# A change to a kernel

A Trainium2 kernel in raw Bass. Each change is traced through the code before it is run; then its result is given, and at the end why.

## The inputs

From the reference program:

~~~python
D_MODEL = 1024
BATCH = 1
SEQ = 1024
DEPTH = 1
DEC_BATCH = 8
DEC_SEQ = 1
PAST_LEN = 4096
PAGE_SIZE = 128
MLA_HEADS = 8
MLA_NOPE = 64
MLA_ROPE = 32
MLA_VDIM = 64
MLA_Q_RANK = 256
MLA_KV_RANK = 128
MLA_SCALE = (MLA_NOPE + MLA_ROPE) ** -0.5
ROPE_THETA = 10000.0
Q_BLOCK = 128
GLA_HEADS = 4
GLA_DK = 64
GLA_DV = 128
GLA_GATE_RANK = 16
GLA_TAU = 16.0
GLA_CHUNK = 64
MLA_WIDTH = MLA_HEADS * MLA_VDIM
GLA_WIDTH = GLA_HEADS * GLA_DV
MIX_WIDTH = MLA_WIDTH + GLA_WIDTH
IN_SPLITS = (MLA_Q_RANK, MLA_KV_RANK, MLA_ROPE, MLA_WIDTH, GLA_HEADS * GLA_DK, GLA_HEADS * GLA_DK, GLA_WIDTH, GLA_GATE_RANK, GLA_WIDTH)
IN_WIDTH = MLA_Q_RANK + MLA_KV_RANK + MLA_ROPE + MLA_WIDTH + 2 * GLA_HEADS * GLA_DK + GLA_WIDTH + GLA_GATE_RANK + GLA_WIDTH
DEEPNORM_ALPHA = (2 * DEPTH) ** 0.25
DEEPNORM_BETA = (8 * DEPTH) ** -0.25
NORM_EPS = 1e-6
kernel_name = "hybrid_mla_gla_deepnorm_adaln_step"
F32 = jnp.float32
~~~

The reference program's inputs, by name, type and shape:

~~~text
x_prompt: float32 [1, 1024, 1024]
x_sample: float32 [8, 1, 1024]
cache_kv_latent: float32 [1, 320, 128, 128]
cache_k_rope: float32 [1, 320, 128, 32]
state_gla: float32 [1, 8, 4, 64, 128]
page_table: int32 [8, 32]
c_prompt: float32 [1, 1024]
c_sample: float32 [8, 1024]
w_ada: float32 [1, 1024, 3072]
b_ada: float32 [1, 3072]
w_in: float32 [1, 1024, 2480]
q_norm_g: float32 [1, 256]
w_uq: float32 [1, 256, 768]
kv_norm_g: float32 [1, 128]
w_uk: float32 [1, 128, 8, 64]
w_uv: float32 [1, 128, 8, 64]
w_gate_up: float32 [1, 16, 256]
b_gate: float32 [1, 256]
gla_norm_g: float32 [1, 4, 128]
w_out: float32 [1, 1024, 1024]
ln_g: float32 [1, 1024]
ln_b: float32 [1, 1024]
~~~

## The kernel

This version passes the check below. Parts that the changes do not touch are left out, as marked.

~~~python
from contextlib import ExitStack
import numpy as np
import concourse.bass as bass
from concourse import mybir
F32 = mybir.dt.float32
F32R = mybir.dt.float32r
I32 = mybir.dt.int32
U8 = mybir.dt.uint8
ALU = mybir.AluOpType
ACT = mybir.ActivationFunctionType
AX_X = mybir.AxisListType.X
P = 128
D = 1024
SEQ = 1024
NB = 8
PAST, PAGE = 4096, 128
H, NOPE, ROPE, VD = 8, 64, 32, 64
QK = NOPE + ROPE
QR, KVR = 256, 128
GH, DK, DV, GR = 4, 64, 128, 16
W_CQ, W_CKV, W_KR, W_GM, W_GQ, W_GK, W_GV, W_GL, W_GG, W_END = (
    int(v) for v in np.cumsum([0, QR, KVR, ROPE, H * VD, GH * DK, GH * DK, GH * DV, GR, GH * DV]))
EPS = 1e-6
ALPHA = 2.0 ** 0.25
MLA_SCALE = float(QK) ** -0.5
GLA_SCALE = float(DK) ** -0.5
TAU = 16.0
T = SEQ // P
KT = D // P
EDGES = (0, 448, 956, 1462, W_GG, W_GG + 256, W_END)
NCH = len(EDGES) - 1
HALF = SEQ // 2
LEVELS = 7
WIDE = 2
ROWS = 16
SUBS = PAGE // ROWS
PAGES = P // SUBS
HALVES = PAST // (P * ROWS)
NSTEPS = NB * HALVES
UNITS = 5
# ... lines 41 to 44 left out
def shape_constants():
    r = np.arange(P)
    c = {}
    c["ident"] = np.eye(P, dtype=np.float32)
# ... lines 49 to 65 left out
    pos = np.concatenate([np.arange(SEQ), np.full(P, PAST)]).astype(np.float32)
# ... lines 67 to 83 left out
    c["pick"] = g1
# ... lines 85 to 92 left out
def hybrid_step(nc, a, o):
    with ExitStack() as ctx:
        def sb(name, shape, dt=F32):
            return ctx.enter_context(nc.sbuf_tensor("s_" + name, shape, dt))
        def sem(name):
            return ctx.enter_context(nc.semaphore(name))
        def in_turn(*uses):
            views = []
            for name, shape, dt in uses[:-1]:
                with nc.sbuf_tensor("s_" + name, shape, dt) as v:
                    views.append(v)
            return views + [sb(*uses[-1])]
        z_parts, z_r, z = in_turn(("out_parts", [P, KT * D + 4 * KT * P], F32R), ("z_r", [P, T, W_END], F32R),
                                  ("z", [P, T, W_END], F32))
        x_buf, h_b, w_out_lo, kt_buf = in_turn(("x", [P, KT * SEQ], F32), ("h_b", [P, 2, KT, HALF], F32R),
                                               ("w_out_lo", [P, KT, D], F32R), ("kt", [P, H * SEQ], F32))
        h_a, act_parts, act_buf = in_turn(("h_a", [P, 2, KT, HALF], F32R), ("act_parts", [P, KT * SEQ], F32R),
                                          ("mixT", [P, KT, SEQ], F32))
# ... lines 111 to 113 left out
        zs = sb("zs", [NB, W_END])
# ... lines 115 to 118 left out
        ident = sb("ident", [P, P])
        after = sb("after", [P, P])
# ... lines 121 to 133 left out
        F, w_uq = in_turn(("front", [P, 2 * H * QK], F32), ("w_uq", [P, 2, H * QK], F32))
# ... lines 135 to 138 left out
        g_kv = sb("g_kv", [P, KVR])
# ... lines 140 to 146 left out
        banks = ctx.enter_context(nc.psum_tensor("banks", [P, 8, 512], F32))
        taken = [0]
        def carve(n, *dims, rows=P, at=None, region=None):
            region = C if region is None else region
            start = taken[0] if at is None else at
            taken[0] = start + n
            v = region[0:rows, start:start + n]
            if len(dims) > 1:
                names = "abcd"[:len(dims)]
                v = v.rearrange(f"p ({' '.join(names)}) -> p {' '.join(names)}",
                                **{k: d for k, d in zip(names, dims)})
            return v
        z_flat = z[:].rearrange("p t n -> p (t n)")
        ada_ring = [z_flat[:, 2 * D * k:2 * D * k + 2 * D] for k in range(KT)]
        ada_gate = z[:, :, W_END - D:W_END]
        H0, L0 = EDGES[1], EDGES[1] + HALF
        taken[0] = KT * 2 * D
        c_in = carve(D, rows=9, region=z_flat)
        modA = carve(512, region=z_flat)
        taken[0] = 0
# ... lines 167 to 179 left out
        assert taken[0] <= 2 * H * QK
        sq_junk = carve(QR, at=512, region=F)
        rtmp = carve(T * ROPE, T, ROPE, region=F)
        assert taken[0] <= 512 + 2 * KT * 32 + 2 * KT + 3 * KT * NB
        h_raw = [z[:, k, H0:L0] for k in range(KT)]
        x_s = z[0:NB, T - 1, L0 + EDGES[1]:L0 + EDGES[1] + D]
        assert taken[0] <= 2 * H * QK and KT * 2 * D + D + 512 <= (T - 1) * W_END + L0
        def in_C(at, c, parts):
            w = EDGES[c + 1] - EDGES[c]
            return carve(KT * w, KT, w, at=at, region=C_parts if parts else C)
# ... lines 190 to 196 left out
        taken[0] = 0
# ... lines 198 to 202 left out
        la = [carve(256) for _ in range(2)]
        esuf = carve(256)
        qb = [carve(256) for _ in range(2)]
        kdec = [carve(256) for _ in range(2)]
        dec = [carve(2) for _ in range(2)]
# ... lines 208 to 213 left out
        la_hi, la_lo = ([carve(256, region=C_parts) for _ in range(2)] for _ in range(2))
        after_r = carve(P, region=C_parts)
        S = carve(2 * DV, 2, DV)
        assert taken[0] <= CN, taken[0]
        act_flat = act_buf[:].rearrange("p k s -> p (k s)")
        taken[0] = 0
        sums = carve((LEVELS + 1) * P, region=act_parts)
        sums_raw = carve((LEVELS + 1) * P, at=taken[0], region=act_flat)
        taken[0] -= (LEVELS + 1) * P
        es = carve((LEVELS + 1) * 256, LEVELS + 1, 2, P, region=act_flat)
        kq = [carve(512, region=act_flat) for _ in range(2)]
        assert taken[0] <= 4 * SEQ
        LAT, RO = ROWS * KVR, ROWS * ROPE
        def slab(t):
            return z[:, t, W_GV:W_GV + SEQ]
        q_tok = z[:, 1, W_GV:W_GV + H * QK]
        q_rt = z[:, 1, W_GV + H * QK:W_GV + H * (QK + ROPE)]
        Pm = [slab(3), slab(4), slab(0)]
        PTb = [slab(t).rearrange("p (j s) -> p j s", j=T) for t in (5, 6, 7)]
        MLA_AT = 2 * LAT + 2 * RO
        taken[0] = MLA_AT
        QTb = [z[0:QK, 2, W_GV:W_GV + H * P].rearrange("p (h s) -> p h s", h=H), carve(H * P, H, P, rows=QK)]
# ... lines 236 to 240 left out
        o_new = carve(NB * (KVR + 1), NB, KVR + 1, rows=H)
# ... lines 242 to 251 left out
        assert taken[0] <= CN, taken[0]
        s_kr4 = z[0:NB, 6, W_CKV:W_KR].rearrange("p (a e) -> p a e", a=4)
        s_qz = z[:, 0:2, 0:QR].rearrange("p t (b x) -> p t b x", b=NB)
        s_o4 = z[:, 2:4, 0:QR]
        s_o = z[0:NB, 4:6, 0:QR]
        taken[0] = 0
        sq = carve(H * QK, rows=NB)
        sq_r = carve(H * ROPE, rows=NB)
        sq4 = carve(H * 4 * ROPE, H, 4, ROPE, rows=NB)
        assert taken[0] <= LAT
        state = carve(NB * 2 * DV, NB, 2, DV, at=0)
        taken[0] = LAT
        s_zg = carve(256, rows=NB)
        s_zn = carve(256, rows=NB)
        s_zm = carve(256, rows=NB)
        s_la = carve(256, rows=NB)
        s_gg = carve(512, rows=NB)
        s_junk = carve(512, rows=NB)
        s_gl = s_junk
        assert taken[0] <= 2 * LAT
        s_ss = sb("s_ss", [NB, 8])
        w_ukT = carve(H * P, H, P, rows=NOPE)
        assert taken[0] <= MLA_AT
        s_kz = [carve(2 * 256, 2, 256, at=2 * LAT + 512 * i, rows=NB) for i in range(2)]
        zr = z_flat
# ... lines 277 to 295 stand in the diff
        selw = carve(NB * SPLITS * 32, NB, SPLITS, 32, region=zr)
        assert taken[0] <= W_END + W_GV
        taken[0] = W_END + W_GV + SEQ
        wt = carve(NB * SPLITS, NB, SPLITS, region=zr)
        nmin = carve(NB, region=zr)
        nm_all = carve(NB, region=zr)
        gmin = carve(H, region=zr, rows=NB)
        gbc = carve(P, region=zr, rows=NB)
        rden = carve(2, region=zr)
        o_q = carve(2 * KVR, 2, KVR, region=zr)
        oT_lat = carve(2 * P, 2, P, region=zr)
# ... lines 307 to 312 stand in the diff
        taken[0] = 0
        y_part = carve(D)
        r_t = carve(D)
        y_t = carve(D)
        x_t = carve(D)
        g_ln = carve(D)
        b_ln = carve(D)
        gateP = carve(D)
        gateS = carve(D, rows=NB)
        bst = carve(12)
        bag = carve(2)
        lr = carve(2)
        assert taken[0] <= CN, taken[0]
        const_in = sem("const_in")
        held = sem("held")
        x_in = [sem(f"x_in{i}") for i in range(2)]
        ada_in = [sem(f"ada_in{i}") for i in range(KT)]
        gate_in = sem("gate_in")
        gate_used = sem("gate_used")
        uq_in = sem("uq_in")
        w_in_in = [sem(f"w_in_in{i}") for i in range(NCH)]
        padded = sem("padded")
        masks_ready = sem("masks_ready")
        chain_d = sem("chain_d")
# ... lines 337 to 402 left out
        qt_done = sem("qt_done")
# ... lines 404 to 406 left out
        sc_done = sem("sc_done")
        mx_ready = sem("mx_ready")
        p_ready = sem("p_ready")
        pn_ready = sem("pn_ready")
        pt_done = sem("pt_done")
        pt_copied = sem("pt_copied")
        pv_done = sem("pv_done")
        mixed = sem("mixed")
# ... lines 415 to 418 left out
        PREP = {n: i + 1 for i, n in enumerate((
# ... lines 420 to 424 left out
        MERGE = {n: i + 1 for i, n in enumerate(("min", "gmin", "d", "selw", "half", "oq", "oT"))}
        p_idx = samp("idx")
# ... lines 427 to 443 left out
        f_in = [samp(f"f_in{i}") for i in range(UNITS)]
# ... lines 445 to 473 left out
        N_PAIRS_OF_HEADS = T * H // 2
        def first_step(i):
            return H // 2 * i if i <= PAIRED else PAIRED_STEPS + H * (i - PAIRED)
# ... lines 477 to 489 left out
        assert len(SLOTS) == PIECES
        def pieces_before(i, v):
            return min(PIECES, sum(1 for at in SLOTS if at < (i, v)))
        def piece_at(s):
            i = STEPS[s][0] if s < len(STEPS) else T
            at = (i, s - first_step(i)) if i < T else None
            n = SLOTS.index(at) + 1 if at in SLOTS else 0
# ... lines 497 to 499 left out
        def halves_of(v, s):
            return v.rearrange("p (b two s) -> p b two s", two=2, s=s)
        def keys_then_queries(t, s):
            v = kq[t % 2]
            return bass.AP(v.tensor, v.offset, [v.ap[0], [2 * s, P // s], [256 + s, 2], [1, s]])
        def V(j, h):
            return z[:, j, W_GQ + VD * h:W_GQ + VD * h + VD]
        def gT(i):
            return z[:, i, W_GM:W_GQ].rearrange("p (h s) -> p h s", h=4)
        def score_bank(s):
            return banks[:, 2 * (s % 2):2 * (s % 2) + 2, :].rearrange("p b n -> p (b n)")
        def score_of(s, u):
            return score_bank(s)[:, 512 * u:512 * u + P * (STEPS[s][0] + 1)]
        def weights_of(s, u):
            w = P * (STEPS[s][0] + 1)
            return Pm[s % 3][:, w * u:w * u + w]
        BY_DVE = (0, 3, 6)
        BY_ACT = tuple(k for k in range(KT) if k not in BY_DVE)
        def x_bank(half, k):
            return (k if k < 7 else 1) if half == 0 else 2 + k % 6
        def w_parts_ready(c, k):
            return k + 1 if c == 0 else KT + 2 * (c - 1) + k // 4 + 1
        def brought(eng, half, k):
# ... lines 523 to 528 stand in the diff
            eng.sem_inc(held, 1)
        CONSTS = [
            (ident[:], a["c_ident"]), (after[:], a["c_after"]),
            (future[:], a["c_future"]), (pairs_f, a["c_pairs"]), (rope[:], a["c_rope"]),
            (near[:], a["c_near"]),
            (own[:], a["c_own"]), (own8[:], a["c_own8"]), (sub[:], a["c_sub"]),
            (sel[:], a["c_sel"]),
            (w_uk[:], a["w_uk"].rearrange("r h n -> r (h n)")),
            (w_uv[:], a["w_uv"].rearrange("r h n -> r (h n)")),
            (w_gu[0:GR, :], a["w_gate_up"]), (w_gu[GR:GR + 1, :], a["b_gate"]),
            (gain[:], a["gla_norm_g"].rearrange("h v -> v h")),
            (g_q[:], a["q_norm_g"].to_broadcast([P, QR])),
            (g_kv[:], a["kv_norm_g"].to_broadcast([P, KVR])),
            (b_gt[:], a["b_gate"].to_broadcast([P, GH * DK])),
            (g_gla[:], a["gla_norm_g"].rearrange("h v -> (h v)").unsqueeze(0).to_broadcast([P, GH * DV])),
        ]
        EARLY = [(c_in[0:NB, :], a["c_sample"]), (c_in[NB:NB + 1, :], a["c_prompt"]),
                 (x_s[:], a["x_sample"]), (fold[:], a["c_fold"])]
        for g in range(4):
            EARLY.append((modA[32 * g:32 * g + 32, :], a["b_ada"][:, 512 * g:512 * g + 512].to_broadcast([32, 512])))
        for g in range(2):
            EARLY.append((modB[32 * g:32 * g + 32, :],
                          a["b_ada"][:, 2048 + 512 * g:2560 + 512 * g].to_broadcast([32, 512])))
# ... lines 552 to 558 left out
        def _(sp):
# ... lines 560 to 595 left out
            sp.dma_start(w_uq[:], a["w_uq"].rearrange("(k p) n -> p k n", p=P)).then_inc(uq_in, 16)
# ... lines 597 to 604 left out
            with nc.allow_non_contiguous_dma(reason="page numbers"):
                tab = a["page_table"].rearrange("b (c g) -> g (b c)", g=PAGES)
                for g in range(PAGES):
                    sp.dma_start(pt_i[SUBS * g:SUBS * g + SUBS, :], tab[g:g + 1, :].to_broadcast([SUBS, NSTEPS])).then_inc(p_pt, 16)
            sp.wait_ge(p_out, 32)
            sp.wait_ge(S_out, 32)
            sp.dma_start(o_new[:, :, 0:KVR], o["kv_sample"][:, :, 0, :].to_broadcast([H, NB, KVR])).then_inc(p_rows, 16)
# ... lines 612 to 619 left out
            sp.wait_ge(mixed, N_PAIRS_OF_HEADS)
            sp.dma_start(pick, a["c_pick"]).then_inc(p_tabs, 16)
# ... lines 622 to 633 left out
            with sp.Fori(0, T - 1, 1) as t:
                sp.wait_ge(y_var, t + 2)
                sp.dma_start(x_t, x_p[:, bass.ds(t + 1, 1), :]).then_inc(xt_in, 16)
                sp.wait_ge(y_ready, t + 2)
                sp.dma_start(o["y_prompt"][0, bass.ds(t * P, P), :], y_t).then_inc(y_out, 16)
# ... lines 639 to 645 left out
        def _(pool):
# ... lines 647 to 653 left out
            pool.wait_ge(sproj_copied, NCH)
            nc.gpsimd.memset(glT, 1.0).then_inc(padded, 1)
            nc.gpsimd.memset(S, 0.0).then_inc(padded, 1)
            nc.gpsimd.memset(attm, 0.0).then_inc(padded, 1)
            nc.gpsimd.tensor_copy(after_r, after[:]).then_inc(tables_ready, 1)
            pool.wait_ge(sums_in, 16)
            nc.gpsimd.tensor_copy(sums, sums_raw).then_inc(tables_ready, 1)
            def decay_parts(t):
                pool.wait_ge(la_ready, t + 1)
                if t > 1:
                    pool.wait_ge(cum_done, 5 * (t - 1))
                nc.gpsimd.tensor_copy(la_hi[t % 2], la[t % 2]).then_inc(la_hi_ready, 1)
                pool.wait_ge(la_hi_ready, t + 1)
                nc.gpsimd.tensor_tensor(la_lo[t % 2], la[t % 2], la_hi[t % 2], ALU.subtract).then_inc(la_parts_ready, 1)
            for t in range(T):
                decay_parts(t)
            pool.wait_ge(cum_done, 5 * T)
            for v in (s_cqT, qlw, qrw):
                nc.gpsimd.memset(v, 0.0).then_inc(p_padded, 1)
            nc.gpsimd.memset(nm[:, :, HALVES], -NEG).then_inc(p_padded, 1)
            pool.wait_ge(kv_out, 32)
            pool.wait_ge(a_copied, 3 * T)
            pool.wait_ge(p_norm, 1)
# ... lines 677 to 683 stand in the diff
                    pool.wait_ge(p_pe, PREP["qlat"])
                else:
                    pool.wait_ge(p_pe, PREP["kv0"] + pair - 2)
                nc.gpsimd.tensor_tensor(s_kz[pair % 2], zs[:, W_GK:W_GV].unsqueeze(1).to_broadcast([NB, 2, 256]),
                                        own8[:, 2 * pair:2 * pair + 2].unsqueeze(2).to_broadcast([NB, 2, 256]), ALU.mult).then_inc(p_kz, 1)
            for i in range(T):
                pool.wait_ge(qp_copied, 2 * i + 2)
                q3 = q_tok.rearrange("p (h e) -> p h e", h=H)[:, :, NOPE:QK]
                r3 = q_rt.rearrange("p (h e) -> p h e", h=H)
                hr = ROPE // 2
                cs, sn = (rope[:, i, v:v + 1, :].to_broadcast([P, H, ROPE]) for v in range(2))
                nc.gpsimd.tensor_tensor(r3[:, :, 0:hr], q3[:, :, hr:ROPE], sn[:, :, 0:hr], ALU.mult).then_inc(rope_step, 1)
                nc.gpsimd.tensor_tensor(r3[:, :, hr:ROPE], q3[:, :, 0:hr], sn[:, :, hr:ROPE], ALU.mult).then_inc(rope_step, 1)
                pool.wait_ge(rope_step, 3 * i + 2)
                nc.gpsimd.tensor_tensor(q3, q3, cs, ALU.mult).then_inc(rope_step, 1)
                pool.wait_ge(rope_step, 3 * i + 3)
                nc.gpsimd.tensor_tensor(q3, q3, r3, ALU.add).then_inc(q_roped, 1)
                if i == 1:
                    nc.gpsimd.memset(s_qz, 0.0).then_inc(p_padded, 1)
# ... lines 703 to 722 stand in the diff
                pool.wait_ge(f_mx, n - 2)
                gather(n)
            def low_mixed(t, u):
                pool.wait_ge(h_hi_ready, t + (2 * KT + 1))
                hold(pool)
                nc.gpsimd.tensor_tensor(m_lo[u], mixT[:, :, bass.ds(t * P, P)], m_hi[u], ALU.subtract).then_inc(m_staged, 1)
            for t in range(2):
                low_mixed(t, t)
            with pool.Fori(1, T // 2, 1) as j:
                for u in range(2):
                    low_mixed(j * 2 + u, u)
        @block.scalar
        def _(act):
            act.dma_start(CONSTS[0][0], CONSTS[0][1]).then_inc(ident_in, 16)
            for dst, src in EARLY:
                act.dma_start(dst, src).then_inc(early_in, 16)
            act.wait_ge(early_in, N_EARLY)
            nc.scalar.activation(c_in, c_in, ACT.Silu).then_inc(silu_done, 1)
            def split_w(c):
                act.wait_ge(w_in_in[c], 16)
                for j in range(0, KT, 4):
                    nc.scalar.activation(w_hi[c][:, j:j + 4, :], w_raw[c][:, j:j + 4, :], ACT.Copy).then_inc(w_hi_ready, 1)
# ... lines 745 to 772 left out
            def latent_norms():
                act.wait_ge(proj_copied, T)
                act.wait_ge(padded, 3)
                for t in range(T):
# ... lines 777 to 780 left out
                    nc.scalar.activation(sq_junk[:, 0:KVR], z[:, t, W_CKV:W_KR], ACT.Square, accum_out=ss[:, 1, t:t + 1]).then_inc(chain_a, 1)
# ... lines 782 to 785 left out
                nc.scalar.activation(sq_junk[0:NB, 0:KVR], zs[:, W_CKV:W_KR], ACT.Square, accum_out=s_ss[:, 1:2]).then_inc(chain_a, 1)
# ... lines 787 to 789 left out
                nc.scalar.activation(lnss[:, 1, :], ss[:, 1, :], ACT.Ln, bias=eps_t[:], scale=1.0 / KVR).then_inc(chain_a, 1)
                act.wait_ge(chain_a, 2 * T + 2)
                nc.scalar.activation(s_ss[:, 2:3], s_ss[:, 0:1], ACT.Ln, bias=eps_t[0:NB], scale=1.0 / QR).then_inc(chain_a, 1)
                nc.scalar.activation(s_ss[:, 3:4], s_ss[:, 1:2], ACT.Ln, bias=eps_t[0:NB], scale=1.0 / KVR).then_inc(chain_a, 1)
# ... lines 794 to 811 left out
            def silu(c0, c1, chunks):
                act.wait_ge(proj_copied, T * chunks)
                act.wait_ge(sproj_copied, chunks)
                nc.scalar.activation(z[:, :, c0:c1], z[:, :, c0:c1], ACT.Silu).then_inc(silu_done, 1)
                nc.scalar.activation(zs[:, c0:c1], zs[:, c0:c1], ACT.Silu).then_inc(silu_done, 1)
            assert EDGES[2] >= W_GQ and W_GG == EDGES[4]
# ... lines 818 to 844 left out
            def latent_values_out(t):
                act.wait_ge(kv_done, t + 1)
                act.wait_ge(kdec_ready, t + 1)
                nc.scalar.activation(z[:, t, W_GQ:W_GV], banks[:, 2, :], ACT.Copy).then_inc(v_copied, 1)
# ... lines 849 to 892 left out
            def q_half(i, q):
                act.wait_ge(qp_done, 2 * i + q + 1)
                if i > 0:
                    act.wait_ge(qt_done, 2 * i)
                nc.scalar.activation(q_tok[:, 384 * q:384 * q + 384], banks[:, q_bank(i, q), 0:384], ACT.Copy, scale=MLA_SCALE).then_inc(qp_copied, 1)
            def qt_half(i, q):
                act.wait_ge(qt_done, 2 * i + q + 1)
                if i > 1:
                    act.wait_ge(sc_done, first_step(i - 1))
# ... lines 902 to 975 left out
            def transposed_out(r):
                if r >= 3:
                    act.wait_ge(pv_done, pair_of(r - 3) + 1)
# ... lines 979 to 992 left out
            def weights(n):
# ... lines 994 to 997 left out
                nc.scalar.activation(p_s[n % 2], banks[:, 5, 0:P], ACT.Exp, bias=nm[:, b, c:c + 1],
                                     accum_out=o_all[:, b, c, KVR:KVR + 1]).then_inc(f_p, 1)
            for s in range(len(STEPS) + LAG):
                i = STEPS[s][0] if s < len(STEPS) else T
                v = s - first_step(i)
# ... lines 1003 to 1011 left out
                if s == len(STEPS):
                    act.wait_ge(qt_done, 2 * T)
# ... lines 1014 to 1033 left out
            act.wait_ge(mixed, N_PAIRS_OF_HEADS)
# ... lines 1035 to 1037 left out
            for n in range(NSTEPS):
                if n + 2 < NSTEPS:
                    for j in (0, 1):
                        keys_out(n + 2, j)
                if n + 1 < NSTEPS:
                    weights(n + 1)
                if n + 2 < NSTEPS:
# ... lines 1045 to 1048 left out
            def high_mixed(t, u):
                nc.scalar.activation(m_hi[u], mixT[:, :, bass.ds(t * P, P)], ACT.Copy).then_inc(h_hi_ready, 1)
# ... lines 1051 to 1078 left out
        def _(dve):
# ... lines 1080 to 1089 left out
            for k in range(KT):
                dve.wait_ge(w_hi_ready, k // 4 + 1)
                dve.wait_ge(ada_used, min(KT, (k * W_END + L0 + EDGES[1] - 1) // (2 * D) + 1))
# ... lines 1093 to 1095 left out
            nc.vector.tensor_tensor(modA, banks[:, 6, :], modA, ALU.add).then_inc(mod_ready, 1)
# ... lines 1097 to 1100 left out
            nc.vector.tensor_scalar(kv(scT), mt[:, :, 2:4, NB].rearrange("p s g -> p g s"), 1.0, None, ALU.add).then_inc(modT_ready, 1)
            dve.wait_ge(modT_ready, 2)
            def bring(half, k):
# ... lines 1104 to 1107 left out
                nc.vector.tensor_scalar(h_raw[k], banks[:, x_bank(half, k), :], scT[:, k:k + 1], shT[:, k:k + 1],
                                        ALU.mult, ALU.add).then_inc(evac_d, 1)
# ... lines 1110 to 1114 left out
            for half in range(2):
                bring(half, 0)
                if half == 0:
                    for g in range(2):
                        nc.vector.tensor_copy(shsT[:, 4 * g:4 * g + 4, :], mt[:, :, g, 0:NB]).then_inc(chain_d, 1)
                        nc.vector.tensor_scalar(scsT[:, 4 * g:4 * g + 4, :], mt[:, :, 2 + g, 0:NB], 1.0, None, ALU.add).then_inc(chain_d, 1)
# ... lines 1121 to 1127 left out
                if half == 0:
# ... lines 1129 to 1133 left out
                    nc.vector.tensor_tensor(hsT[:, :, 0:NB], hs_tmp, shsT, ALU.add).then_inc(hs_ready, 1)
            dve.wait_ge(gate_used, 1)
            nc.vector.tensor_tensor(modB[0:64], banks[0:64, 7, :], modB[0:64], ALU.add).then_inc(mod_ready, 1)
            nc.vector.tensor_copy(modB[64:P], banks[64:P, 7, :]).then_inc(mod_ready, 1)
            for c in range(NCH):
# ... lines 1139 to 1143 left out
                if c == 1:
# ... lines 1145 to 1159 left out
                    nc.vector.tensor_tensor(kr, kr, rtmp, ALU.add).then_inc(normed, 1)
# ... lines 1161 to 1169 left out
                    nc.vector.tensor_tensor(s_kr, s_kr, rtmp_s, ALU.add).then_inc(p_norm, 1)
# ... lines 1171 to 1194 left out
            def scaled(t):
# ... lines 1196 to 1213 left out
                nc.vector.tensor_tensor(kdec[t % 2], esuf, z[:, t, W_GK:W_GV], ALU.mult).then_inc(kdec_ready, 1)
# ... lines 1215 to 1231 left out
            def state_next(t):
# ... lines 1233 to 1236 left out
                for hp in range(2):
                    nc.vector.scalar_tensor_tensor(out=S[:, hp, :], in0=S[:, hp, :], scalar=dec[t % 2][:, hp:hp + 1],
                                                   in1=banks[:, 3, P * hp:P * hp + P], op0=ALU.mult, op1=ALU.add).then_inc(S_ready, 1)
# ... lines 1240 to 1269 left out
            def rotate(q3, tmp3, cs, sn, rows, n0):
# ... lines 1271 to 1278 left out
                return nc.vector.tensor_tensor(q3, q3, tmp3, ALU.add)
            def mix(p):
                i, hp = p // 4, p % 4
                dve.wait_ge(pv_done, p + 1)
                dve.wait_ge(gt_copied, i + 1)
                nc.vector.tensor_tensor(mixT[:, hp, P * i:P * i + P], banks[:, 6, 0:P], gT(i)[:, hp, :], ALU.mult).then_inc(mixed, 1)
            r8 = slice(0, NB)
            cs_s, sn_s = rope[0:NB, T, 0, :], rope[0:NB, T, 1, :]
            def samples_piece(n):
# ... lines 1288 to 1298 left out
                if n == PREP["gate"]:
                    dve.wait_ge(p_pe, n)
                    nc.vector.tensor_tensor(s_zg, banks[0:NB, 7, 0:256], b_gt[r8], ALU.add).then_inc(p_free, 1)
# ... lines 1302 to 1313 left out
                if n == PREP["wT1"]:
                    dve.wait_ge(p_ln, 1)
                    nc.vector.scalar_tensor_tensor(out=s_la, in0=s_zn, scalar=-1.0 / TAU, in1=s_zm, op0=ALU.mult, op1=ALU.add).then_inc(p_la, 1)
# ... lines 1317 to 1327 left out
                if n == PREP["init"]:
                    dve.wait_ge(p_pe, n)
                    nc.vector.memset(o_new[:, :, KVR:KVR + 1], 1.0)
# ... lines 1331 to 1338 left out
                if PREP["kv0"] <= n <= PREP["kv3"]:
# ... lines 1340 to 1342 left out
                    for b in range(2 * (n - PREP["kv0"]), 2 * (n - PREP["kv0"]) + 2):
                        for hp in range(2):
                            c0 = 256 * (b % 2) + P * hp
                            last = nc.vector.scalar_tensor_tensor(out=state[:, b, hp, :], in0=state[:, b, hp, :], scalar=s_decT[:, hp, b:b + 1],
                                                                  in1=banks[:, 7, c0:c0 + P], op0=ALU.mult, op1=ALU.add)
                    last.then_inc(p_free, 1)
                if n == PREP["o0"]:
                    nc.vector.tensor_tensor(s_gg, zs[:, W_GG:W_END], g_gla[r8], ALU.mult).then_inc(chain_d, 1)
# ... lines 1351 to 1365 left out
            def largest_scores(s):
                i, heads = STEPS[s]
                c = 2 * (s % 4)
                dve.wait_ge(sc_done, s + 1)
                if i >= PAIRED:
                    diag = score_of(s, 0)[:, P * i:P * i + P]
                    nc.vector.tensor_tensor(diag, diag, future[:], ALU.add).then_inc(chain_d, 1)
                    dve.wait_ge(chain_d, n_d + 1)
                    nc.vector.tensor_reduce(nmx[:, c:c + 1], score_of(s, 0), AX_X, ALU.max, negate=True).then_inc(mx_ready, 1)
                else:
                    diag = banks[:, 2 * (s % 2):2 * (s % 2) + 2, P * i:P * i + P]
                    nc.vector.tensor_tensor(diag, diag, future[:].unsqueeze(1).to_broadcast([P, 2, P]), ALU.add).then_inc(chain_d, 1)
# ... lines 1378 to 1394 left out
            for s in range(len(STEPS) + 5):
                i = STEPS[s][0] if s < len(STEPS) else T
                v = s - first_step(i)
                for p in range(N_PAIRS_OF_HEADS):
# ... lines 1399 to 1420 left out
            def weights_out(n):
# ... lines 1422 to 1424 left out
                nc.vector.tensor_copy(pTx[n % 2][:, :, :, 0:H],
                                      banks[:, 6, 0:P].rearrange("p (g r q) -> p g r q", g=4, r=4)).then_inc(f_pTc, 1)
            def values_out(n):
                b, c = divmod(n, HALVES)
                dve.wait_ge(f_o, n + 1)
                nc.vector.tensor_copy(o_all[:, b, c, 0:KVR], banks[:, 7, 0:KVR]).then_inc(f_oc, 1)
            dve.wait_ge(mixed, N_PAIRS_OF_HEADS)
            for v in pTx:
# ... lines 1433 to 1435 left out
            for n in range(NSTEPS):
                weights_out(n)
                if n + 1 < NSTEPS:
# ... lines 1439 to 1455 left out
            for f in range(2):
                nc.vector.reciprocal(rden[:, f:f + 1], banks[:, 2 + f, KVR:KVR + 1]).then_inc(chain_d, 1)
            n_d += 2
            dve.wait_ge(chain_d, n_d)
            for f in range(2):
                nc.vector.tensor_scalar(o_q[:, f, :], banks[:, 2 + f, 0:KVR], rden[:, f:f + 1], None, ALU.mult).then_inc(f_dm, 1)
# ... lines 1462 to 1471 left out
            def norm_out(t, rows, gate, bk):
                v = slice(0, rows)
                at = lambda c: t * 5 + (n_d + c)
# ... lines 1475 to 1478 left out
                nc.vector.scalar_tensor_tensor(out=r_t[v], in0=x_t[v], scalar=ALPHA, in1=r_t[v], op0=ALU.mult, op1=ALU.add).then_inc(chain_d, 1)
                dve.wait_ge(chain_d, at(1))
                for q in range(2):
                    nc.vector.bn_stats(bst[v, 6 * q:6 * q + 6], r_t[v, 512 * q:512 * q + 512]).then_inc(chain_d, 1)
                dve.wait_ge(chain_d, at(3))
# ... lines 1484 to 1488 left out
                dve.wait_ge(chain_d, at(4))
                nc.vector.tensor_tensor(y_t[v], y_t[v], g_ln[v], ALU.mult).then_inc(chain_d, 1)
                dve.wait_ge(chain_d, at(5))
                nc.vector.tensor_tensor(y_t[v], y_t[v], b_ln[v], ALU.add).then_inc(y_ready, 1)
# ... lines 1493 to 1497 left out
        def _(pe):
            pe.wait_ge(ident_in, 16)
            pe.wait_ge(early_in, N_EARLY)
            for k in range(KT):
                last = nc.tensor.transpose(banks[:, 4, NB * k:NB * k + NB], x_s[:, P * k:P * k + P], ident[0:NB, 0:NB])
            last.then_inc(x_transposed, 1)
            pe.wait_ge(silu_done, 1)
            for k in range(KT):
                last = nc.tensor.transpose(banks[:, 5, 9 * k:9 * k + 9], c_in[:, P * k:P * k + P], ident[0:9, 0:9])
# ... lines 1507 to 1515 left out
            for s_ in range(4):
                last = nc.tensor.transpose(banks[:, 7, P * s_:P * s_ + P], modA[:, P * s_:P * s_ + P], ident[:])
            last.then_inc(modT_done, 1)
            def rows_transposed(half, k):
# ... lines 1520 to 1523 left out
                for t in range(4):
                    last = nc.tensor.transpose(banks[:, x_bank(half, k), P * t:P * t + P],
                                               x_all[:, 4 * half + t, P * k:P * k + P], ident[:])
# ... lines 1527 to 1557 left out
            def rows_projected(c, t):
# ... lines 1559 to 1572 left out
                for k in range(KT):
# ... lines 1574 to 1577 left out
                    for n, (h_, w_) in enumerate(((h_hi, w_hi), (h_hi, w_lo), (h_lo, w_hi))):
# ... lines 1579 to 1606 left out
            def latent_rows(t):
                pe.wait_ge(normed, 1)
                pe.wait_ge(qkT_copied, 2 * t + 2)
                for q in range(3):
                    nc.tensor.transpose(banks[:, 6, P * q:P * q + P], z[:, t, P * q:P * q + P], ident[:])
                nc.tensor.transpose(banks[0:QK, 6, 384:512], z[:, t, W_KR - NOPE:W_GM], ident[:]).then_inc(a_transposed, 1)
# ... lines 1613 to 1621 left out
            def gate_rows(t):
# ... lines 1623 to 1626 left out
                nc.tensor.transpose(banks[0:GR, 7, 256:384], z[:, t, W_GL:W_GG], ident[:]).then_inc(gl_transposed, 1)
            def key_query_rows(t):
                if t > 0:
                    pe.wait_ge(k_copied, 2 * t)
                for q in range(4):
                    last = nc.tensor.transpose(banks[:, 6, P * q:P * q + P], z[:, t, W_GQ + P * q:W_GQ + P * q + P], ident[:])
# ... lines 1633 to 1656 left out
            def near_products(t, levels):
# ... lines 1658 to 1663 left out
                for n in levels:
                    for hp in range(2):
                        for g in range(4):
                            for par in range(2):
                                rows, c0 = slice(64 * par, 64 * par + 64), P * hp + 32 * g
                                left = kq[t % 2][rows, c0:c0 + 32] if n == 0 else xs[rows, n + WIDE - 1, c0:c0 + 32]
                                right = kq[t % 2][rows, 256 + c0:256 + c0 + 32] if n == 0 else left
# ... lines 1671 to 1674 left out
            def far_products(t):
                if t > 0:
                    pe.wait_ge(gated_ready, t)
                for hp in range(2):
                    for par in range(2):
                        rows, c0 = slice(64 * par, 64 * par + 64), P * hp
                        nc.tensor.matmul(banks[0:64, 4 + par, 256 + 64 * hp:320 + 64 * hp], xs[rows, 0, c0:c0 + 64], xs[rows, 0, c0 + 64:c0 + 128],
                                         start=True, stop=True)
                for hp in range(2):
                    for blk in range(2):
                        for par in range(2):
                            rows, c0, at = slice(64 * par, 64 * par + 64), P * hp + 64 * blk, 96 - 32 * blk
                            last = nc.tensor.matmul(banks[at:at + 32, 4 + par, 256 + 32 * hp:288 + 32 * hp], xs[rows, 1, c0:c0 + 32],
                                                    xs[rows, 1, c0 + 32:c0 + 64], start=True, stop=True)
                last.then_inc(far_done, 1)
            def outputs(t):
# ... lines 1691 to 1698 left out
                for h in range(GH):
                    last = nc.tensor.matmul(gla_out(h), attm[:, h % 2, h // 2, :], z[:, t, W_GV + P * h:W_GV + P * h + P], start=False, stop=(h >= 2))
                last.then_inc(o_done, 1)
                pe.wait_ge(kdec_ready, t + 1)
                for h in range(GH):
                    rows = slice(64 * (h % 2), 64 * (h % 2) + 64)
                    last = nc.tensor.matmul(banks[rows, 3, P * (h // 2):P * (h // 2) + P], kdec[t % 2][:, 64 * h:64 * h + 64],
                                            z[:, t, W_GV + P * h:W_GV + P * h + P], start=True, stop=True)
                last.then_inc(state_done, 1)
            def gated_columns(t):
# ... lines 1709 to 1715 left out
                for h in range(GH):
                    last = nc.tensor.transpose(banks[:, mixed_bank(t), P * h:P * h + P], gated[:, P * h:P * h + P], ident[:])
                last.then_inc(gated_T, 1)
            def q_proj(i, q):
# ... lines 1720 to 1728 left out
                for k in range(2):
                    last = nc.tensor.matmul(banks[:, q_bank(i, q), 0:384], z[:, i, P * k:P * k + P], w_uq[:, k, 384 * q:384 * q + 384],
                                            start=(k == 0), stop=(k == 1))
                last.then_inc(qp_done, 1)
            def q_transpose(i, q):
# ... lines 1734 to 1736 left out
                for h in range(4):
                    last = nc.tensor.transpose(banks[0:QK, q_bank(i, q), P * h:P * h + P], q_tok[:, QK * (4 * q + h):QK * (4 * q + h) + QK], ident[:])
                last.then_inc(qt_done, 1)
            def gate_columns_transposed(i):
# ... lines 1741 to 1743 left out
                for q in range(4):
                    last = nc.tensor.transpose(banks[:, 7, P * q:P * q + P], z[:, i, W_GM + P * q:W_GM + P * q + P], ident[:])
                last.then_inc(gt_done, 1)
            def head_scores(s):
# ... lines 1748 to 1752 left out
                for u, h in enumerate(heads):
# ... lines 1754 to 1757 left out
                last.then_inc(sc_done, 1)
# ... lines 1759 to 1801 left out
            def products(p):
# ... lines 1803 to 1805 left out
                if p > 0:
                    pe.wait_ge(mixed, p)
# ... lines 1808 to 1812 left out
                last.then_inc(pv_done, 1)
            i8 = ident[0:NB, 0:NB]
            def samples_piece(n):
# ... lines 1816 to 1828 left out
                if n in (PREP["q0"], PREP["q1"]):
                    q = n - PREP["q0"]
                    for k in range(2):
                        last = nc.tensor.matmul(banks[0:32, 7, 0:384], s_cqT[:, k, :], w_uq[:, k, 384 * q:384 * q + 384], start=(k == 0), stop=(k == 1))
                if n == PREP["gate"]:
                    last = nc.tensor.matmul(banks[0:NB, 7, 0:256], s_glT, w_gu[0:GR, :], start=True, stop=True)
                if n in (PREP["wT0"], PREP["wT1"]):
                    for h in range(4):
                        c0 = NOPE * (4 * (n - PREP["wT0"]) + h)
                        last = nc.tensor.transpose(banks[0:NOPE, 7, P * h:P * h + P], w_uk[:, c0:c0 + NOPE], ident[:])
# ... lines 1839 to 1855 left out
                if PREP["kv0"] <= n <= PREP["kv3"]:
                    pair = n - PREP["kv0"]
                    pe.wait_ge(p_kz, pair + 1)
                    for b in range(2):
                        for h in range(GH):
                            rows = slice(64 * (h % 2), 64 * (h % 2) + 64)
                            c0 = 256 * b + P * (h // 2)
                            last = nc.tensor.matmul(banks[rows, 7, c0:c0 + P], s_kz[pair % 2][:, b, 64 * h:64 * h + 64],
                                                    zs[:, W_GV + P * h:W_GV + P * h + P], start=True, stop=True)
# ... lines 1865 to 1871 left out
                                                        state[rows, 4 * kk + g, hp, :], start=(kk == 0), stop=(kk == 1))
                if n == PREP["o"]:
                    last = nc.tensor.matmul(banks[0:32, 7, :], fold[:], s_o4, start=True, stop=True)
                if n == PREP["T3"]:
                    pe.wait_ge(p_gl, 1)
                    for q in range(4):
                        last = nc.tensor.transpose(banks[:, 7, NB * q:NB * q + NB], s_gl[:, P * q:P * q + P], i8)
                last.then_inc(p_pe, 1)
            def weights_turned(r):
                pe.wait_ge(pn_ready, r + 1)
                for g in range((blocks_of(r) + 3) // 4):
                    k0 = groups(r) + g
                    if k0 >= 2:
                        pe.wait_ge(pt_copied, k0 - 1)
                    for b in range(4 * g, min(4 * g + 4, blocks_of(r))):
                        last = nc.tensor.transpose(banks[:, 4 + k0 % 2, P * (b % 4):P * (b % 4) + P], Pm[r % 3][:, P * b:P * b + P], ident[:])
                    last.then_inc(pt_done, 1)
            def after_pieces(n):
                if n:
                    pe.wait_ge(p_free, n)
            def piece(s, i, q_copies, qt_copies):
                pe.wait_ge(gt_copied, i + 1)
                pe.wait_ge(qp_copied, q_copies)
# ... lines 1895 to 1906 stand in the diff
                    pe.wait_ge(f_Tc, 5 * n)
                for g in range(4):
                    last = nc.tensor.transpose(banks[:, 4, P * g:P * g + P], kro[n % UNITS][:, P * g:P * g + P], ident[:])
                last.then_inc(f_T, 1)
            for s in range(len(STEPS) + LAG):
                i = STEPS[s][0] if s < len(STEPS) else T
                v = s - first_step(i)
                if i >= PAIRED and v == 0 and i < T:
                    gate_columns_transposed(i)
                if s == 1:
                    pe.wait_ge(S_ready, 2 * T)
                if 0 < s < len(STEPS):
                    head_scores(s)
                if i < PAIRED:
                    if v == 0 and i > 0:
                        gate_columns_transposed(i)
                    if v == 1:
                        q_proj(i + 1, 1)
                    if s == 2:
                        gated_columns(T - 1)
                    if v == 2 and piece_at(s):
                        piece(s, i, 2 * i + 4, 2 * i + 2)
                    if v == 3:
# ... lines 1930 to 1936 left out
                if s >= LAG:
                    r = s - LAG
                    weights_turned(r)
                    for p in range(N_PAIRS_OF_HEADS):
                        if last_step(p) == r - 1 and p < N_PAIRS_OF_HEADS - 1:
# ... lines 1942 to 1957 left out
                    if i + 1 < T and v in (5, 6):
                        q_transpose(i + 1, v - 5)
                    if piece_at(s):
                        piece(s, i, 2 * min(T, i + 1 + (v >= 4)), 2 * min(T, i + 1 + (v >= 7)))
            def scores(n):
                pe.wait_ge(f_Tc, 5 * n + 5)
                if n >= 1:
                    pe.wait_ge(f_p, n)
                for r in range(4):
                    for g in range(4):
                        nc.tensor.matmul(banks[32 * g:32 * g + 32, 5, 0:P], qlw[:, n // HALVES, 24 - H * r:56 - H * r],
                                         latT(n, g)[:, P * r:P * r + P], start=(r == 0), stop=False)
                for g in range(4):
                    last = nc.tensor.matmul(banks[32 * g:32 * g + 32, 5, 0:P], qrw[:, n // HALVES, :], kroT[n % 2][:, g, :], start=False, stop=True)
                last.then_inc(f_sc, 1)
            def weights_transposed(n):
                pe.wait_ge(f_p, n + 1)
                if n >= 1:
                    pe.wait_ge(f_pTc, n)
                nc.tensor.transpose(banks[:, 6, 0:P], p_s[n % 2], ident[:]).then_inc(f_pT, 1)
            def weighted(n):
                pe.wait_ge(f_pTc, n + 1)
                if n >= 1:
# ... lines 1981 to 1990 stand in the diff
                    keys_transposed(n, j)
                rotary_transposed(n)
            pe.wait_ge(pt_copied, groups(len(STEPS)))
            rotary_transposed(0)
            products(N_PAIRS_OF_HEADS - 1)
            pe.wait_ge(mixed, N_PAIRS_OF_HEADS)
            pe.wait_ge(p_free, PIECES)
            all_transposed(1)
            scores(0)
            for n in range(NSTEPS):
                weights_transposed(n)
                if n + 1 < NSTEPS:
                    scores(n + 1)
                if n + 2 < NSTEPS:
                    all_transposed(n + 2)
                weighted(n)
            pe.wait_ge(f_dm, MERGE["min"])
            nc.tensor.transpose(banks[0:NB, 0, 0:P], nmin, ident[:]).then_inc(p_pe, 1)
            pe.wait_ge(f_dm, MERGE["gmin"])
            nc.tensor.transpose(banks[:, 1, 0:NB], gbc, ident[0:NB, 0:NB]).then_inc(p_pe, 1)
            pe.wait_ge(f_dm, MERGE["selw"])
            pe.wait_ge(p_rows, 16)
            for c in range(SPLITS):
                for b in range(NB):
# ... lines 2015 to 2017 left out
                    last = nc.tensor.matmul(banks[32 * g:32 * g + 32, 2 + b // 4, 0:KVR + 1], selw[rows, b, c, :], values,
# ... lines 2019 to 2021 left out
            for f in range(2):
                last = nc.tensor.transpose(banks[:, 4, P * f:P * f + P], o_q[:, f, :], ident[:])
# ... lines 2024 to 2031 left out
            for q in range(2):
                nc.tensor.matmul(banks[:, 2 + q, :], pick[:, q, 0:P], modB[:], start=True, stop=True)
                last = nc.tensor.matmul(banks[0:32, 4 + q, :], pick[:, q, P:P + 32], modB[:], start=True, stop=True)
# ... lines 2035 to 2037 left out
            pe.wait_ge(f_oc, NSTEPS)
# ... lines 2039 to 2049 left out
            def project_out(t, u, first):
# ... lines 2051 to 2053 left out
                for k in range(KT):
# ... lines 2055 to 2058 left out
                    for q in range(2):
                        for n, (m_, w_) in enumerate(((m_hi, w_out_hi), (m_hi, w_out_lo), (m_lo, w_out_hi))):
# ... lines 2061 to 2068 left out
_OUTS = [
    ("y_prompt", (1, SEQ, D)), ("y_sample", (NB, 1, D)), ("kv_prompt", (1, 1, SEQ, KVR)),
    ("kr_prompt", (1, 1, SEQ, ROPE)), ("st_prompt", (1, 1, GH, DK, DV)), ("kv_sample", (1, NB, 1, KVR)),
    ("kr_sample", (1, NB, 1, ROPE)), ("st_sample", (1, NB, GH, DK, DV)),
]
_INS = ["x_prompt", "x_sample", "cache_kv_latent", "cache_k_rope", "state_gla", "page_table", "c_prompt",
        "c_sample", "w_ada", "b_ada", "w_in", "q_norm_g", "w_uq", "kv_norm_g", "w_uk", "w_uv", "w_gate_up",
        "b_gate", "gla_norm_g", "w_out", "ln_g", "ln_b"]
def kernel(**inputs):
# ... lines 2078 to 2085 left out
    lead = {"x_prompt", "cache_kv_latent", "cache_k_rope", "state_gla", "w_ada", "w_in", "w_uq", "w_uk", "w_uv",
# ... lines 2087 to 2099 left out
    return tuple(r.results[0]["out_" + name] for name, _ in _OUTS)
~~~

## The check

Each version is built for the chip and then run in the instruction-level simulator with its race detector on. The run must end, and the outputs must be finite and agree with the reference within bounds. A version can fail by a data race, a semaphore race, a deadlock, NaN or inf, wrong values, a read of memory that it has not written, or a refusal by the build. The simulator fills memory that was never written with NaN and refuses most reads of bytes that still belong to an earlier tile.

## Change 1, to the kernel above

~~~diff
--- before.py
+++ after.py
@@ -277,19 +277,31 @@
         taken[0] = 3 * W_END
         lat = [carve(LAT, at=LAT * i) for i in range(2)]
         kro = [carve(RO, at=2 * LAT + RO * i) for i in range(2)]
+        EARLY_SLABS = (1, 2)
+        lat.append(None)
+        kro.append(w_uq[:].rearrange("p k n -> p (k n)")[:, 0:RO])
+        FIRST_KEYS = (4, 6)
         taken[0] = 3 * W_END
-        lat += [carve(LAT, region=zr) for _ in range(2, UNITS)]
-        kro += [carve(RO, region=zr) for _ in range(2, UNITS)]
-        latT1 = carve(4 * 512, 4, 512, region=zr)
+        lat.append(carve(LAT, region=zr))
+        kro.append(carve(RO, region=zr))
+        pTx = [carve(4 * 4 * 40, 4, 4, 40, region=zr) for _ in range(2)]
+        assert taken[0] <= FIRST_KEYS[0] * W_END + W_GV
+        taken[0] = FIRST_KEYS[0] * W_END + W_GV + SEQ
+        lat.append(carve(LAT, region=zr))
+        kro.append(carve(RO, region=zr))
         kroT1 = carve(4 * P, 4, P, region=zr)
-        pTx = [carve(4 * 4 * 40, 4, 4, 40, region=zr) for _ in range(2)]
         p_s = [carve(P, region=zr) for _ in range(2)]
         pick = carve(2 * (P + 32), 2, P + 32, region=zr)
+        assert taken[0] <= FIRST_KEYS[1] * W_END + W_GV
+        taken[0] = FIRST_KEYS[1] * W_END + W_GV + SEQ
+        latT1 = carve(4 * 512, 4, 512, region=zr)
         assert taken[0] <= T * W_END, taken[0]
-        latT0 = z[:, 1:3, W_GV:W_GV + SEQ].rearrange("p t (j s) -> p t j s", j=2)
         kroT0 = z[:, 0, W_GM:W_GQ].rearrange("p (g s) -> p g s", g=4)
         def latT(n, j):
-            return latT0[:, j // 2, j % 2, :] if n % 2 == 0 else latT1[:, j, :]
+            return slab(FIRST_KEYS[j // 2])[:, 512 * (j % 2):512 * (j % 2) + 512] if n % 2 == 0 else latT1[:, j, :]
+        def cached(n, r):
+            u, c0 = n % UNITS, KVR * r
+            return slab(EARLY_SLABS[c0 // SEQ])[:, c0 % SEQ:c0 % SEQ + KVR] if u == 2 else lat[u][:, c0:c0 + KVR]
         kroT = [kroT0, kroT1]
         taken[0] = W_GQ
         o_all = carve(NB * HALVES * (KVR + 1), NB, HALVES, KVR + 1, region=zr)
@@ -307,6 +319,7 @@
         assert taken[0] <= 2 * W_END + W_GV
         pt_i = ctx.enter_context(nc.sbuf_tensor("s_pt", [P, NSTEPS], I32))
         idx = ctx.enter_context(nc.sbuf_tensor("s_idx", [P, NSTEPS], I32))
+        idx_half = ctx.enter_context(nc.sbuf_tensor("s_idx_half", [P, 2, NSTEPS], I32))
         taken[0] = 0
         w_out_hi = carve(KT * D, KT, D, region=z_parts)
         m_hi, m_lo = ([carve(KT * P, KT, P, region=z_parts) for _ in range(2)] for _ in range(2))
@@ -523,6 +536,7 @@
             mine, signal = (BY_DVE, evac_d) if k in BY_DVE else (BY_ACT, evac_a)
             eng.wait_ge(signal, half * len(mine) + mine.index(k) + 1)
         lat_rows = a["cache_kv_latent"].rearrange("n (s r) d -> (n s) (r d)", r=ROWS)
+        lat_half_rows = a["cache_kv_latent"].rearrange("n (s r) d -> (n s) (r d)", r=ROWS // 2)
         kro_rows = a["cache_k_rope"].rearrange("n (s r) d -> (n s) (r d)", r=ROWS)
         block = ctx.enter_context(nc.Block())
         def hold(eng):
@@ -677,7 +691,12 @@
             nc.gpsimd.tensor_copy(s_kr4, s_kr.unsqueeze(1).to_broadcast([NB, 4, ROPE])).then_inc(p_norm, 1)
             def gather(n):
                 at = bass.IndirectOffsetOnAxis(ap=idx[:, n:n + 1], axis=0)
-                nc.gpsimd.indirect_dma_start(lat[n % UNITS], None, lat_rows, at).then_inc(f_in[n % UNITS], 16)
+                if n % UNITS == 2:
+                    for half, t in enumerate(EARLY_SLABS):
+                        at_half = bass.IndirectOffsetOnAxis(ap=idx_half[:, half, n:n + 1], axis=0)
+                        nc.gpsimd.indirect_dma_start(slab(t), None, lat_half_rows, at_half).then_inc(f_in[2], 16)
+                else:
+                    nc.gpsimd.indirect_dma_start(lat[n % UNITS], None, lat_rows, at).then_inc(f_in[n % UNITS], 16)
                 nc.gpsimd.indirect_dma_start(kro[n % UNITS], None, kro_rows, at).then_inc(f_in[n % UNITS], 16)
             def keys_of(pair):
                 if pair < 2:
@@ -703,20 +722,26 @@
                     pool.wait_ge(p_pt, 16 * PAGES)
                     pool.wait_ge(const_in, N_CONST)
                     nc.gpsimd.tensor_scalar(idx[:], pt_i[:], float(SUBS), sub[:, 0:1], ALU.mult, ALU.add).then_inc(p_idx, 1)
+                    pool.wait_ge(p_idx, 1)
+                    for half in range(2):
+                        nc.gpsimd.tensor_scalar(idx_half[:, half, :], idx[:], 2.0, float(half), ALU.mult, ALU.add).then_inc(p_idx, 1)
                 if i == 4:
                     keys_of(0)
                     keys_of(1)
                 if i == 5:
                     keys_of(2)
                     keys_of(3)
-            pool.wait_ge(p_idx, 1)
+            pool.wait_ge(p_idx, 3)
             pool.wait_ge(p_pe, PREP["o1"])
             pool.wait_ge(p_out, 64)
             gather(0)
+            pool.wait_ge(qt_done, 2 * T)
+            pool.wait_ge(sc_done, first_step(T - 1))
+            gather(2)
             pool.wait_ge(p_pe, PREP["T3"])
             gather(1)
-            pool.wait_ge(mixed, N_PAIRS_OF_HEADS)
-            for n in range(2, UNITS):
+            pool.wait_ge(pv_done, N_PAIRS_OF_HEADS)
+            for n in range(3, UNITS):
                 gather(n)
             for n in range(UNITS, NSTEPS):
                 pool.wait_ge(f_o, n - UNITS + 1)
@@ -1895,12 +1920,11 @@
                 pe.wait_ge(qt_copied, qt_copies)
                 samples_piece(piece_at(s))
             def keys_transposed(n, j):
-                pe.wait_ge(f_in[n % UNITS], 32 * (n // UNITS + 1))
+                pe.wait_ge(f_in[n % UNITS], (48 if n % UNITS == 2 else 32) * (n // UNITS + 1))
                 if n >= 1:
                     pe.wait_ge(f_Tc, 5 * (n - 1) + j + 1)
                 for r in range(4):
-                    c0 = KVR * (4 * j + r)
-                    last = nc.tensor.transpose(banks[:, j, P * r:P * r + P], lat[n % UNITS][:, c0:c0 + KVR], ident[:])
+                    last = nc.tensor.transpose(banks[:, j, P * r:P * r + P], cached(n, 4 * j + r), ident[:])
                 last.then_inc(f_T, 1)
             def rotary_transposed(n):
                 if n >= 1:
@@ -1981,10 +2005,9 @@
                     pe.wait_ge(f_oc, n)
                 for r in range(4):
                     for g in range(4):
-                        c0 = KVR * (4 * g + r)
                         window = pTx[n % 2][:, g, :, :].rearrange("p r q -> p (r q)")[:, 32 * r:32 * r + 32]
                         last = nc.tensor.matmul(banks[32 * g:32 * g + 32, 7, 0:KVR], window,
-                                                lat[n % UNITS][:, c0:c0 + KVR], start=(r == 0), stop=(r == 3))
+                                                cached(n, 4 * g + r), start=(r == 0), stop=(r == 3))
                 last.then_inc(f_o, 1)
             def all_transposed(n):
                 for j in range(4):
~~~

### Trace

1. The diff, in order.
 - Carving: `lat[2]` becomes slabs 1 and 2 of `z`, and `kro[2]` becomes 512 columns of `w_uq`. Units 3 and 4, `pTx`, `kroT1`, `p_s`, `pick` and `latT1` move. Even `latT` goes to slabs 4 and 6. `cached` is new.
 - `idx_half`, I32 [P, 2, 16], is a new tensor.
 - `lat_half_rows` is a view of the cache with 8 rows per record.
 - `gather(n)`: unit 2 takes two half gathers plus the rotary one, all on `f_in[2]`.
 - Pool: `idx_half` is computed, `p_idx` reaches 3, gather(2) moves before gather(1), and gathers 3 and 4 wait on `pv_done` instead of `mixed`.
 - PE: the `f_in` target is 48 for unit 2, and keys and values are read through `cached`.

2. Constants. The cumulative widths give W_CKV=256, W_KR=384, W_GM=416, W_GQ=928, W_GK=1184, W_GV=1440, W_GL=1952, W_GG=1968, W_END=2480. LAT=2048, RO=512, HALVES=2, NSTEPS=16. A slab is columns 1440..2464 of a row tile.

3. Layout sums, in columns of `z_flat`.
 - From 7440: lat[3] ends at 9488, kro[3] at 10000, pTx at 11280. The assert limit is 4*2480+1440=11360, so it holds.
 - From 12384: lat[4] ends at 14432, kro[4] at 14944, kroT1 at 15456, p_s at 15712, pick at 16032. The limit is 16320.
 - From 17344: latT1 ends at 19392, with limit 19840.
 - Slab 4 is 11360..12384 and slab 6 is 16320..17344. Both lie in gaps, so no steady-state buffers overlap.
 - `o_all` runs from 928 to 2992. `selw` follows and is asserted to end by 3920, where slab 1 starts. The merge names resume at 4944 and end by 6400, where slab 2 starts. The long-lived unit 2 is therefore not overlaid.

4. Index arithmetic. With r=8 a page has 16 records. `idx` is page*8+sub, and `idx*2+half` is page*16+2*sub+half, which is the right record of 1024 floats. Half 0 fills slab 1 with cache rows 0..7, and half 1 fills slab 2. `cached(2, 8)` has c0=1024 and selects slab 2 column 0; `cached(2, 15)` selects columns 896..1024. The mapping matches `lat[u][:, c0:c0+KVR]`. Both indirect operands are [P, 1], and gathers are legal on Pool.

5. Does Pool read `idx` before it is written? `pool.wait_ge(p_idx, 1)` stands between. The two additions take `p_idx` to 3, and `pool.wait_ge(p_idx, 3)` comes before any gather. The fp32 arithmetic is exact below 2^24, the bound for which would be page*16. The growth is 128 bytes per partition; the total cannot be formed from the printed lines.

6. Is slab 1 free at gather(2)? It holds `q_tok` and `q_rt`. Pool's last addition raises `q_roped`, and PE transposes afterwards into `qt_done`. `pool.wait_ge(qt_done, 2 * T)` means tile 7's second half has been transposed. Closed.

7. Is slab 2 free? `QTb[0]` serves even i, the last being i=6. `sc_done` at `first_step(7)` covers all of its scores. TensorE matmuls complete in program order by the Trainium skill's tensor engine page, so earlier ones are finished too. Odd i=7 uses `QTb[1]` in C. `V(j, h)` ends at column 1440, below both slabs, so products still to come do not read the gathered bytes. The old even `latT`, which occupied these slabs, has moved away.

8. Is `w_uq` dead at gather(2)? Readers are `q_proj` and pieces q0 and q1. The q_proj of tile 7 precedes its transposes, hence `qt_done` 16. Pool has also passed `p_pe` at `PREP["o1"]`. The PREP list is only partly printed, but o1 consumes later products than q0 and q1. `F` shares those bytes only for the front, before the w_uq load.

9. Semaphore counts for unit 2. n=2 raises `f_in[2]` by 16 three times, so the wait is 48*(0+1). n=7 needs 96 and n=12 needs 144. Other units keep 32 per use. Two DMAs sharing one semaphore are dangerous at intermediate values; here PE waits for the full sum of all three, and the next use is held by `f_o`. For n=7 that means `f_o` ≥ 3, after weighted(2). Its keys were transposed earlier on the same in-order PE. Closed.

10. Can the new Pool waits deadlock? gather(0) is issued before them. `qt_done` 16 comes from PE during i=6, needing only Pool's eight rope rounds, already issued. `sc_done` needs no later gather. Piece T3 needs `p_gl`, which is not from Pool. No cycle.

11. Gathers 3 and 4 wait only on `pv_done` 32. What can DVE still be reading? `products(31)` waits `mixed` ≥ 31, so only mix(31) may be open. It reads `gT(7)`, at 17776..18288, and bank 6. Units 3 and 4 cover 7440..10000 and 12384..14944, which miss it. The last products have already read V(3..5) and slab 5. `s_o4` and `s_o` in tiles 3 to 5 are consumed before T3, already awaited.

12. `latT1` now covers `gT(7)`. PE issues `all_transposed(1)` after `mixed` 32, and its copy waits for those transposes. `pTx`, `p_s` and `pick` are likewise first written after `mixed` 32; the printed SP and DVE lines wait for it. Closed.

13. Hardest place: the copies of `latT(0, j)`. PE runs `rotary_transposed(0)` after the loop but before `products(31)`, so keys_transposed(0, j) sits in left-out loop lines and ACT copies it before its `mixed` wait. The destinations are now slab 4 = `Pm[1]` and slab 6 = `PTb[1]`. Are these idle then?

14. The slot depends on `len(STEPS)`, which is 64-4*PAIRED. With PAIRED=3 there are 52 steps. The last pair uses steps 50 and 51, slots 2 and 0; slot 1 last holds step 49. `Pm[1]` is free after weights_turned(49), and `PTb[1]` after products(30). Both precede the end of the PE loop, and an in-order PE makes a later key transpose imply that they are finished. With PAIRED=4 there are 48 steps, and step 46 would leave slot 1 needed by products(31): a race. The value of PAIRED and the positions of the key transposes and copies are left out.

15. The printed lines do not establish a conflict. The slab pair (4, 6) is exactly slot 1 of both rings, which is the earliest-freed slot for 52 steps. The pair (3, 5) would be the corresponding one for 48. The choice agrees with the first reading, without proving it.

16. Weighing. Index, counts, layout sums and the early gather close on printed lines. The riskiest new access is the first key copy into slab 6, closed only if products(30) precedes its transposes on PE. The riskiest printed one is gather(2) into slabs 1 and 2, closed by `pool.wait_ge(qt_done, 2 * T)` and the `sc_done` wait. The forecast is a pass, with a data race in slabs 4 or 6 as the residual risk.

Verdict before the run: it passes the check (chance of passing: 69 in 100).

### Result

The version failed with a data race.

~~~text
RaceCondition: Single-core race (core 0)
WRITE(s_z) without proper synchronization with prior op WRITE(s_z) which is DVE instruction #603, but this WRITE is only synchronized with DVE instructions through #601.
Prior Instruction I-3190 : DVE TensorScalarPtr wait:S[chain_d]>=123 out=[dt.float32@s_z_set+11360:[[19840, 128], [1, 1024]]] in=[dt.float32@s_z_set+11360:[[19840, 128], [1, 1024]], dt.float32@s_temps_set+6164:[[8432, 128], [1, 1]]] op0=AluOpType.mult reverse0=False op1=AluOpType.bypass reverse1=False apply_transpose=False is_tensor_scalar_addr=False is_scalar_tensor_tensor=False is_tensor_tensor_scan=False negate_second_output=False  update:S[pn_ready]++1
Current Instruction I-1629 : ACT Activation wait:S[samp_f_T]>=1 out=[dt.float32@s_z_set+11360:[[19840, 128], [1, 512]]] in=[dt.float32@banks_set:[[4096, 128], [1, 512]], 0, 1, 0] func=ActivationFunctionType.Copy  update:S[samp_f_Tc]++1
~~~

## Trying a fix

Step 14's unfavourable branch: DVE #603 normalises `Pm[1]` (columns 11360..12384, raising `pn_ready`), while the ACT copy into `latT(0, 0)`, released by `samp_f_T` 1, is ordered only through #601. `FIRST_KEYS` set this off. Even `latT` needs bytes outside every weight ring; slab 6 (`PTb[1]`) needs the same cure.

~~~diff
--- before.py
+++ after.py
@@ -281,23 +281,18 @@
         lat.append(None)
         kro.append(w_uq[:].rearrange("p k n -> p (k n)")[:, 0:RO])
-        FIRST_KEYS = (4, 6)
-        taken[0] = 3 * W_END
-        lat.append(carve(LAT, region=zr))
-        kro.append(carve(RO, region=zr))
+        taken[0] = 3 * W_END + W_GQ
+        for _ in range(3, UNITS):
+            lat.append(carve(LAT, region=zr))
+            kro.append(carve(RO, region=zr))
         pTx = [carve(4 * 4 * 40, 4, 4, 40, region=zr) for _ in range(2)]
-        assert taken[0] <= FIRST_KEYS[0] * W_END + W_GV
-        taken[0] = FIRST_KEYS[0] * W_END + W_GV + SEQ
-        lat.append(carve(LAT, region=zr))
-        kro.append(carve(RO, region=zr))
         kroT1 = carve(4 * P, 4, P, region=zr)
         p_s = [carve(P, region=zr) for _ in range(2)]
         pick = carve(2 * (P + 32), 2, P + 32, region=zr)
-        assert taken[0] <= FIRST_KEYS[1] * W_END + W_GV
-        taken[0] = FIRST_KEYS[1] * W_END + W_GV + SEQ
         latT1 = carve(4 * 512, 4, 512, region=zr)
         assert taken[0] <= T * W_END, taken[0]
         kroT0 = z[:, 0, W_GM:W_GQ].rearrange("p (g s) -> p g s", g=4)
+        latT0 = [z[:, t, W_GM:W_GQ] for t in (2, 3)] + [w_uq[:].rearrange("p k n -> p (k n)")[:, RO + 512 * j:RO + 512 * j + 512] for j in range(2)]
         def latT(n, j):
-            return slab(FIRST_KEYS[j // 2])[:, 512 * (j % 2):512 * (j % 2) + 512] if n % 2 == 0 else latT1[:, j, :]
+            return latT0[j] if n % 2 == 0 else latT1[:, j, :]
         def cached(n, r):
             u, c0 = n % UNITS, KVR * r
~~~

Even `latT` now uses `gT(2)`, `gT(3)` and `w_uq` columns 512..1536, dead after mix(15) and the q products. Units 3 and 4 fill 8368..13488, clear of `gT(7)`; `latT1` ends at 17904, below 19840. `o_q` and `oT_lat` overlap `gT(2)` only in the merge. Left-out uses of `w_uq`, and output staging over the moved units, are the remaining risk; a pass is more likely than not. Chance of passing: 79 in 100.

The patched version passed the check.

The run confirms that the reported race is gone; no chip ran it. Moving the keys out of both rings cures the fault and keeps the early gather(2). "Even `latT` needs bytes outside every weight ring" is too strong: a ring slot whose last use is ordered first would serve. "Step 14's unfavourable branch" claims more than the message shows: the message gives no step count, and that branch had `products(31)` reading slot 1, while the reported conflict is a weight write to `Pm[1]`. No run tested the slab 6 move alone. The loop lines that place the key transposes are left out, so only the passing run shows that the last uses of `gT(2)`, `gT(3)` and `w_uq` are ordered before the new copies. Where `o_q` and `oT_lat` fall depends on `SPLITS`, whose value is left out.

## Why change 1 failed

The deciding rule is in the message: two writes to the same bytes need an ordering. The Trainium skill's architecture page says engines run in parallel unless a semaphore orders them. Before the change, the even keys used slabs 1 and 2, outside the `Pm` and `PTb` rings. With the change, a chip could overwrite weights or keys; that is not run.

The trace in hindsight. Steps 13 and 14 reached the right ring slot and wrote down one branch with a race in it: "With PAIRED=4 there are 48 steps, and step 46 would leave slot 1 needed by products(31): a race." That is a conflict with a read of `PTb[1]`; the reported one is with a write of `Pm[1]`. Step 15 then read the slab choice as a hint: "The choice agrees with the first reading, without proving it." The forecast of a pass still left the order of that copy underived.

The printed code gave a reason to weigh the 48-step branch. `score_of` puts paired heads 512 columns apart, each `P * (i + 1)` wide, so pairing fits through i=3 and PAIRED=4 is the largest value that fits. That does not force the value, and the patched version, which keeps the keys out of both rings, does not settle it.

Step 14's ordering argument for 52 steps is sound only for a key transpose that PE issues after `weights_turned(49)`, which itself waits on `pn_ready`; step 14 said that those positions are left out. Being idle by the end of the PE loop would not order a copy whose transpose is issued earlier in it. Step 16 then named the copy into slab 6 as the riskiest access. The reported conflict was on slab 4, where the condition is that the slot's last weight write and `weights_turned` come before the key transpose.

To carry over. When early data is moved into a slot of a rotating buffer still in use, compute the slot's last step modulo the ring and name the waits and queue order that put the first new write after its last use. Do not take the chosen slot as proof of the step count.
